# A change to a kernel

A Trainium2 kernel in Tile. Each change is traced through the code before it is run; then its result is given, and at the end why.

## The inputs

From the reference program:

~~~python
D_MODEL = 1024
BATCH = 1
SEQ = 256
DEPTH = 2
CHUNK = 64
Q_BLOCK = 128
N_MIXERS = 2
EPS = 1e-6
MLA_HEADS = 16
MLA_NOPE = 64
MLA_ROPE = 32
MLA_V = 64
MLA_Q_LORA = 384
MLA_KV_LORA = 256
MLA_IN = MLA_Q_LORA + MLA_KV_LORA + MLA_ROPE
ROPE_THETA = 10000.0
SSM_EXPAND = 2
D_INNER = SSM_EXPAND * D_MODEL
SSM_HEADDIM = 64
SSM_HEADS = D_INNER // SSM_HEADDIM
SSM_GROUPS = 4
SSM_HPG = SSM_HEADS // SSM_GROUPS
SSM_STATE = 128
SSM_CONV = 4
SSM_CHUNK = CHUNK
CONV_DIM = D_INNER + 2 * SSM_GROUPS * SSM_STATE
SSM_IN = D_INNER + CONV_DIM + SSM_HEADS
D_FF = 2816
N_EXPERTS = 8
TOP_K = 2
D_EXPERT = 2816
kernel_name = "hybrid_mla_mamba2_moe_adaln_stream"
~~~

The reference program's inputs, by name, type and shape:

~~~text
x: float32 [1, 256, 1024]
c: float32 [1, 1024]
positions: int32 [1, 256]
ada_w: float32 [2, 1024, 6144]
ada_b: float32 [2, 6144]
norm_g: float32 [2, 2, 1024]
mla_w_in: float32 [1, 1024, 672]
mla_q_norm: float32 [1, 384]
mla_kv_norm: float32 [1, 256]
mla_w_uq: float32 [1, 384, 1536]
mla_w_ukv: float32 [1, 256, 2048]
mla_w_out: float32 [1, 1024, 1024]
ssm_w_in: float32 [1, 1024, 5152]
ssm_conv_w: float32 [1, 4, 3072]
ssm_conv_b: float32 [1, 3072]
ssm_dt_bias: float32 [1, 32]
ssm_a_log: float32 [1, 32]
ssm_d: float32 [1, 32]
ssm_norm: float32 [1, 2048]
ssm_w_out: float32 [1, 2048, 1024]
ffn_w_gate: float32 [1, 1024, 2816]
ffn_w_up: float32 [1, 1024, 2816]
ffn_w_down: float32 [1, 2816, 1024]
moe_w_router: float32 [1, 1024, 8]
moe_w_gate: float32 [1, 8, 1024, 2816]
moe_w_up: float32 [1, 8, 1024, 2816]
moe_w_down: float32 [1, 8, 2816, 1024]
final_norm: float32 [1024]
~~~

## The kernel

This version passes the check below. Parts that the changes do not touch are left out, as marked.

~~~python
import math
from contextlib import ExitStack
import numpy as np
import concourse.bass as bass
import concourse.tile as tile
from concourse import mybir
from concourse.bass import ds
from concourse._compat import with_exitstack
F32 = mybir.dt.float32
F32R = mybir.dt.float32r
I32 = mybir.dt.int32
U32 = mybir.dt.uint32
AF = mybir.ActivationFunctionType
ALU = mybir.AluOpType
AX = mybir.AxisListType
PSUM = bass.MemoryType.PSUM
P = 128
S = 256
D = 1024
DC = D // P
EPS = 1e-6
NH, NOPE, ROPE, VD = 16, 64, 32, 64
QL, KVL = 384, 256
DFF = 2816
DI = 2048
SH, SHD, SG, SN = 32, 64, 4, 128
HPG = SH // SG
NE = 8
ATT_SCALE = (NOPE + ROPE) ** -0.5
NEG = -1.0e30
MAGIC = 12582912.0
C_ID, C_V, C_U, C_IOTA, C_FREQ, C_SIGN = 0, 128, 256, 384, 512, 513
NCONST = 514
def const_array():
    a = np.zeros((P, NCONST), np.float32)
    k = np.arange(P)[:, None]
    j = np.arange(P)[None, :]
    a[:, C_ID:C_ID + P] = k == j
    a[:, C_V:C_V + P] = k > j
    a[:, C_U:C_U + P] = k <= j
    a[:, C_IOTA:C_IOTA + P] = j
    freq = (10000.0 ** (-np.arange(0, ROPE, 2) / ROPE)).astype(np.float32)
    a[:, C_FREQ] = freq[np.arange(P) % 16]
    a[:, C_SIGN] = np.where(np.arange(P) % 32 < 16, -1.0, 1.0)
    return a
def rows(ap, n, off=0):
    return bass.AP(tensor=ap.tensor, offset=ap.offset + off, ap=[[P, n], [1, P]])
def bcast(ap, n, off=0, parts=P):
    return bass.AP(tensor=ap.tensor, offset=ap.offset + off, ap=[[0, parts], [1, n]])
@with_exitstack
def body(ctx: ExitStack, tc, x, c, positions, ada_w, ada_b, norm_g,
         mla_w_in, mla_q_norm, mla_kv_norm, mla_w_uq, mla_w_ukv, mla_w_out,
         ssm_w_in, ssm_conv_w, ssm_conv_b, ssm_dt_bias, ssm_a_log, ssm_d, ssm_norm, ssm_w_out,
         ffn_w_gate, ffn_w_up, ffn_w_down,
         moe_w_router, moe_w_gate, moe_w_up, moe_w_down, final_norm, consts, out,
         dbg=None, stop=None):
    nc = tc.nc
    V, A, PE, G, SP = nc.vector, nc.scalar, nc.tensor, nc.gpsimd, nc.sync
    def mark(name, ap):
        if dbg is not None and name in dbg:
            SP.dma_start(dbg[name], ap)
    per = ctx.enter_context(tc.tile_pool(name="per", bufs=1, side="left"))
    rawp = ctx.enter_context(tc.tile_pool(name="rawp", bufs=8, side="left"))
    hlp = ctx.enter_context(tc.tile_pool(name="hlp", bufs=4, side="left"))
    xctx = ctx.enter_context(ExitStack())
    px = xctx.enter_context(tc.tile_pool(name="px", bufs=1, side="right"))
    dctx = ctx.enter_context(ExitStack())
    pd = dctx.enter_context(tc.tile_pool(name="pd", bufs=1, side="right"))
    nrm = dctx.enter_context(tc.tile_pool(name="nrm", bufs=2, side="right"))
    def scoped(ectx, name, bufs=1, side="right"):
        return ectx.enter_context(tc.tile_pool(name=name, bufs=bufs, side=side, reuse_waits="tile"))
    banks = {}
    def psum(ectx, **tags):
        pool = ectx.enter_context(tc.tile_pool(name="ps" + "_".join(tags), bufs=1, space=PSUM, reuse_waits="tile"))
        banks.clear()
        banks.update({t: (pool, t, n) for t, n in tags.items()})
    def pt(tag):
        pool, tag, n = banks[tag]
        return pool.tile([P, 512], F32, tag=tag, name=tag, bufs=n)
    def raw(n):
        t = rawp.tile([P, 2048], F32, tag="raw", name="raw")
        return t[:, :n]
    def load(ap, k):
        n = ap.shape[1]
        t = raw(k * n).rearrange("p (k n) -> p k n", k=k)
        SP.dma_start(t, ap.rearrange("(k p) n -> p k n", p=P))
        return t
    def load8(ap):
        return [load(ap[h * 512:(h + 1) * 512, :], 4) for h in range(2)]
    def hilo(n):
        hi = hlp.tile([P, 1024], F32R, tag="whi", name="whi")
        lo = hlp.tile([P, 1024], F32R, tag="wlo", name="wlo")
        return hi[:, :n], lo[:, :n]
    def split(hi, lo, src):
        A.copy(hi, src)
        V.tensor_sub(lo, src, hi)
    def parts(w):
        k, n = w.shape[1], w.shape[2]
        step = min(k, 1024 // n)
        res = []
        for k0 in range(0, k, step):
            hi, lo = hilo(step * n)
            hi = hi.rearrange("p (k n) -> p k n", k=step)
            lo = lo.rearrange("p (k n) -> p k n", k=step)
            split(hi, lo, w[:, k0:k0 + step, :])
            res += [(hi[:, i, :], lo[:, i, :]) for i in range(step)]
        return res
    def unit8(w, c0, n):
        return parts(w[0][:, :, c0:c0 + n]) + parts(w[1][:, :, c0:c0 + n])
    def cols(ws, sl):
        return [(hi[:, sl], lo[:, sl]) for hi, lo in ws]
    pctx = ctx.enter_context(ExitStack())
    psum(pctx, mm=5, n=2, m=1)
    cT = pd.tile([P, DC], F32, name="cT")
    SP.dma_start(cT, c.rearrange("o (k p) -> p (o k)", p=P))
    cond = pd.tile([P, DC], F32, name="cond")
    A.activation(cond, cT, AF.Silu)
    ones = per.tile([P, P], F32, name="ones")
    g2row = per.tile([P, D], F32, name="g2row")
    V.memset(ones, 1.0)
    eps_t = per.tile([P, 1], F32, name="eps_t")
    V.memset(eps_t, EPS)
    halfpi = per.tile([P, 1], F32, name="halfpi")
    V.memset(halfpi, math.pi / 2)
    cst = per.tile([P, NCONST], F32, name="cst")
    ident = cst[:, C_ID:C_ID + P]
    vecs = pd.tile([P, 3, P], F32, name="vecs")
    vecT = pd.tile([P, 3, P], F32, name="vecT")
    mod = pd.tile([P, 2, 48], F32, name="mod")
    def vec_block(b, n):
        ps = pt("n")
        PE.transpose(ps[:, :n], vecs[:n, b, :], ident[:n, :n])
        V.tensor_copy(vecT[:, b, :n], ps[:, :n])
    def ada_unit(i, u, keep=None, between=None):
        w = load8(ada_w[i, :, u * 512:(u + 1) * 512])
        if between is not None:
            between()
        acc = nrm.tile([P, 512], F32, tag="acc", name="acc") if keep is None else keep
        V.tensor_scalar(acc, w[0][:, 0, :], cond[:, 0:1], None, op0=ALU.mult)
        for k in range(1, DC):
            V.scalar_tensor_tensor(acc, w[k // 4][:, k % 4, :], cond[:, k:k + 1], acc, op0=ALU.mult, op1=ALU.add)
        if keep is not None:
            return
        ps = pt("m")
        for m in range(4):
            PE.matmul(ps[:, m:m + 1], acc[:, m * P:(m + 1) * P], ones[:, 0:1], start=True, stop=True)
        V.tensor_add(mod[:, i, 4 * u:4 * u + 4], ps[:, :4], vecT[:, 0, 48 * i + 4 * u:48 * i + 4 * u + 4])
    gsc = pd.tile([P, 2, 2, DC], F32, name="gsc")
    def make_gsc(i, t):
        sc = mod[:, i, 24 * t + 8:24 * t + 16]
        g = vecT[:, 0, 96 + 16 * i + 8 * t:96 + 16 * i + 8 * t + 8]
        V.scalar_tensor_tensor(gsc[:, i, t, :], sc, 1.0, g, op0=ALU.add, op1=ALU.mult)
    hT_hi = pd.tile([P, DC, S], F32R, name="hT_hi")
    hT_lo = pd.tile([P, DC, S], F32R, name="hT_lo")
    def rstd_of(src, nch, scale):
        ps = pt("n")
        for k in range(nch):
            sq = nrm.tile([P, S], F32, tag="sq", name="sq")
            A.activation(sq, src(k), AF.Square)
            PE.matmul(ps[:, :S], ones, sq, start=(k == 0), stop=(k == nch - 1))
        r = nrm.tile([P, S], F32, tag="rstd", name="rstd")
        A.activation(r, ps[:, :S], AF.Sqrt, bias=eps_t, scale=scale)
        V.reciprocal(r, r)
        return r
    def normmod(i, t):
        r = rstd_of(lambda k: xT[:, k, :], DC, 1.0 / D)
        for k in range(DC):
            g, sh = gsc[:, i, t, k:k + 1], mod[:, i, 24 * t + k:24 * t + k + 1]
            tt = nrm.tile([P, S], F32, tag="tt", name="tt")
            V.scalar_tensor_tensor(tt, xT[:, k, :], g, r, op0=ALU.mult, op1=ALU.mult)
            A.activation(hT_hi[:, k, :], tt, AF.Identity, bias=sh)
            V.scalar_tensor_tensor(hT_lo[:, k, :], tt, sh, hT_hi[:, k, :], op0=ALU.add, op1=ALU.subtract)
    def mm3(ps, pairs, first=True, last=True, skip=False):
        n = len(pairs)
        for i, ((whi, wlo), (ahi, alo)) in enumerate(pairs):
            PE.matmul(ps, whi, ahi, start=(first and i == 0), stop=False, skip_group_check=skip)
            PE.matmul(ps, whi, alo, start=False, stop=False, skip_group_check=skip)
            PE.matmul(ps, wlo, ahi, start=False, stop=(last and i == n - 1), skip_group_check=skip)
    def kouter(regions, act):
        n = len(act)
        for k in range(n):
            for ps, first, ws, sl in regions:
                mm3(ps, [((ws[k][0][:, sl], ws[k][1][:, sl]), act[k])], first=first and k == 0,
                    last=k == n - 1, skip=True)
    def halves(ps, ws):
        return [(ps[:, t * S:(t + 1) * S], t == 0, ws, slice(t * 128, (t + 1) * 128)) for t in range(2)]
    def resid(ps, k, i, t):
        V.scalar_tensor_tensor(xT[:, k, :], ps, mod[:, i, 24 * t + 16 + k:24 * t + 17 + k], xT[:, k, :],
                               op0=ALU.mult, op1=ALU.add)
    xT = px.tile([P, DC, S], F32, name="xT")
    with ExitStack() as ictx:
        x_in = scoped(ictx, "xin").tile([P, 2, D], F32, name="x_in")
        def x_load():
            SP.dma_start(x_in, x[0].rearrange("(j p) d -> p j d", p=P))
        def vec_load():
            SP.dma_start(cst, consts)
            SP.dma_start(vecs[0:96, 0, :], rows(ada_b, 96))
            SP.dma_start(vecs[96:128, 0, :], rows(norm_g, 32))
            SP.dma_start(vecs[0:3, 2, :], rows(mla_q_norm, 3))
            SP.dma_start(vecs[3:5, 2, :], rows(mla_kv_norm, 2))
            SP.dma_start(vecs[5:21, 2, :], rows(ssm_norm, 16))
            vec_block(0, 128)
            vec_block(2, 21)
        ada_unit(0, 0, between=vec_load)
        ada_unit(0, 1, between=x_load)
        for q in range(4):
            ps = pt("n")
            for i in range(4):
                cc, j = 2 * q + i // 2, i % 2
                PE.transpose(ps[:, i * P:(i + 1) * P], x_in[:, j, cc * P:(cc + 1) * P], ident)
            A.copy(xT[:, 2 * q:2 * q + 2, :], ps.rearrange("p (a s) -> p a s", a=2))
        ada_unit(0, 2)
        ada_unit(0, 3)
    make_gsc(0, 0)
    with ExitStack() as lctx:
        mp = scoped(lctx, "mla")
        mctx = lctx.enter_context(ExitStack())
        mi = scoped(mctx, "mlap")
        pos_i = nrm.tile([P, S], I32, tag="sq", name="pos_i")
        SP.dma_start(pos_i, bcast(positions, S))
        ct = mp.tile([P, S], F32, name="ct")
        st = mp.tile([P, S], F32, name="st")
        ang = nrm.tile([P, S], F32, tag="tt", name="ang")
        kk = nrm.tile([P, S], F32, tag="rstd", name="kk")
        V.tensor_copy(ang, pos_i)
        V.tensor_scalar(ang, ang, cst[:, C_FREQ:C_FREQ + 1], None, op0=ALU.mult)
        V.tensor_scalar(kk, ang, 1.0 / (2 * math.pi), None, op0=ALU.mult)
        V.tensor_scalar(kk, kk, MAGIC, None, op0=ALU.add)
        V.tensor_scalar(kk, kk, MAGIC, None, op0=ALU.subtract)
        pieces, rest = [], 2 * math.pi
        for bits in (5, 17, 26, None):
            v = rest if bits is None else math.floor(rest * 2 ** bits) / 2 ** bits
            pieces.append(v)
            rest -= v
        for v in pieces:
            V.scalar_tensor_tensor(ang, kk, -v, ang, op0=ALU.mult, op1=ALU.add)
        V.tensor_scalar(ang, ang, 3.1415925, -3.1415925, op0=ALU.min, op1=ALU.max)
        A.activation(st, ang, AF.Sin)
        V.tensor_scalar(st, st, cst[:, C_SIGN:C_SIGN + 1], None, op0=ALU.mult)
        V.scalar_tensor_tensor(kk, ang, -1.0, ang, op0=ALU.mult, op1=ALU.max)
        A.activation(ct, kk, AF.Sin, bias=halfpi, scale=-1.0)
        mark("ct", ct)
        mark("st", st)
        qT = mp.tile([98, NH, S], F32, name="qT")
        kT = mp.tile([98, NH, S], F32, name="kT")
        G.memset(qT[96:98], 0.0)
        G.memset(qT[96:98, :, 128:192], 1.0)
        G.memset(qT[96:97, :, 128:192], 0.0)
        G.memset(qT[96:97, :, 0:64], 1.0)
        G.memset(kT[96:98], 0.0)
        G.memset(kT[96:98, :, 192:256], NEG)
        G.memset(kT[96:97, :, 192:256], 0.0)
        G.memset(kT[96:97, :, 64:128], NEG)
        normmod(0, 0)
        mark("h", hT_hi.bitcast(F32))
        act = [(hT_hi[:, k, :], hT_lo[:, k, :]) for k in range(DC)]
        wkv = [load(mla_w_in[0, h * 512:(h + 1) * 512, QL:QL + KVL + ROPE], 4) for h in range(2)]
        wq = [load(mla_w_in[0, h * 512:(h + 1) * 512, 0:QL], 4) for h in range(2)]
        ws = []
        for k0, n in ((0, 3), (3, 1), (4, 3), (7, 1)):
            hi, lo = hilo(n * 320)
            hi = hi.rearrange("p (k n) -> p k n", k=n)
            lo = lo.rearrange("p (k n) -> p k n", k=n)
            for d0, s0, m in ((0, 0, 288), (288, 272, 16), (304, 256, 16)):
                split(hi[:, :, d0:d0 + m], lo[:, :, d0:d0 + m], wkv[k0 // 4][:, k0 % 4:k0 % 4 + n, s0:s0 + m])
            ws += [(hi[:, i, :], lo[:, i, :]) for i in range(n)]
        pr = mi.tile([P, 5, S], F32, name="pr")
        ps, ps2 = pt("mm"), pt("mm")
        kouter(halves(ps, ws) + [(ps2[:64, :S], True, ws, slice(256, 320))], act)
        A.copy(pr[:, 3:5, :], ps.rearrange("p (t s) -> p t s", t=2))
        t1 = mi.tile([32, S], F32, name="t1")
        t2 = mi.tile([32, S], F32, name="t2")
        V.tensor_mul(t1, ps2[0:32, :S], ct[0:32, :])
        V.tensor_mul(t2, ps2[32:64, :S], st[32:64, :])
        V.tensor_add(kT[64:96, 0, :], t1, t2)
        for h0, n in ((1, 1), (2, 2), (4, 4), (8, 8)):
            G.tensor_copy(kT[64:96, h0:h0 + n, :], kT[64:96, 0:n, :])
        def latent(k0, n, g0):
            r = rstd_of(lambda k: pr[:, k0 + k, :], n, 1.0 / (n * P))
            hi = mi.tile([P, n, S], F32R, name=f"lat_hi{k0}")
            lo = mi.tile([P, n, S], F32R, name=f"lat_lo{k0}")
            for k in range(n):
                g = vecT[:, 2, g0 + k:g0 + k + 1]
                nt = nrm.tile([P, S], F32, tag="tt", name="nt")
                V.scalar_tensor_tensor(nt, pr[:, k0 + k, :], g, r, op0=ALU.mult, op1=ALU.mult)
                split(hi[:, k, :], lo[:, k, :], nt)
            return [(hi[:, k, :], lo[:, k, :]) for k in range(n)]
        ckv = latent(3, 2, 3)
        ws = parts(wq[0]) + parts(wq[1])
        ps, ps2 = pt("mm"), pt("mm")
        for reg, k in ((ps[:, 0:S], 0), (ps[:, S:2 * S], 1), (ps2[:, 0:S], 2)):
            mm3(reg, list(zip(cols(ws, slice(k * P, (k + 1) * P)), act)))
            A.copy(pr[:, k, :], reg)
        v_sb = mp.tile([P, 2, NH * VD], F32, name="v_sb")
        wh = [load(mla_w_ukv[0, k * P:(k + 1) * P, :], 1)[:, 0, :].rearrange("p (h n) -> p h n", h=NH)
              for k in range(2)]
        for part in range(2):
            ws = []
            for k in range(2):
                hi, lo = hilo(1024)
                split(hi.rearrange("p (h n) -> p h n", h=NH), lo.rearrange("p (h n) -> p h n", h=NH),
                      wh[k][:, :, part * 64:part * 64 + 64])
                ws.append((hi, lo))
            if part == 0:
                for t in range(8):
                    ps = pt("mm")
                    sl = slice(t * 128, (t + 1) * 128)
                    mm3(ps[:, :S], list(zip(cols(ws, sl), ckv)))
# ... lines 309 to 317 left out
        cq = latent(0, 3, 0)
        for b in range(2):
            for i in range(2):
                wh = load(mla_w_uq[0, :, (2 * b + i) * 384:(2 * b + i + 1) * 384], 3)
                wh = wh.rearrange("p k (h n) -> p k h n", h=4)
                hi, lo = hilo(3 * 256)
                hi = hi.rearrange("p (k h n) -> p k h n", k=3, h=4)
                lo = lo.rearrange("p (k h n) -> p k h n", k=3, h=4)
                split(hi, lo, wh[:, :, :, 0:64])
                h0 = b * 8 + i * 4
                for t in range(2):
                    ps = pt("mm")
                    mm3(ps[:, :S], [((hi[:, k, 2 * t:2 * t + 2, :], lo[:, k, 2 * t:2 * t + 2, :]), cq[k])
                                    for k in range(3)])
                    A.copy(qT[0:64, h0 + 2 * t, :], ps[0:64, :S])
                    V.tensor_copy(qT[0:64, h0 + 2 * t + 1, :], ps[64:128, :S])
                hi, lo = hilo(3 * 256)
                hi = hi.rearrange("p (z k h n) -> p z k h n", z=2, k=3, h=4)
                lo = lo.rearrange("p (z k h n) -> p z k h n", z=2, k=3, h=4)
                for zz, d0, m, s0 in ((0, 0, 32, 64), (1, 0, 16, 80), (1, 16, 16, 64)):
                    split(hi[:, zz, :, :, d0:d0 + m], lo[:, zz, :, :, d0:d0 + m], wh[:, :, :, s0:s0 + m])
                sums = []
                for zz, tab in ((0, ct), (1, st)):
                    ps = pt("mm")
                    mm3(ps[:, :S], [((hi[:, zz, k], lo[:, zz, k]), cq[k]) for k in range(3)])
                    tt = mi.tile([P, S], F32, tag=f"qr{zz}", name="qr", bufs=2)
                    V.tensor_mul(tt, ps[:, :S], tab)
                    sums.append(tt)
                V.tensor_add(sums[0], sums[0], sums[1])
                for q in range(4):
                    A.copy(qT[64:96, h0 + q, :], sums[0][32 * q:32 * q + 32, :])
        mark("qT", qT)
        mark("kT", kT)
        mark("v", v_sb)
        mctx.close()
        pctx.close()
        psum(lctx, y=2, sc=2, tp=2, o=1, m=1)
        mw = scoped(lctx, "mlaw", 2)
        wo = load8(mla_w_out[0, :, 0:512]), load8(mla_w_out[0, :, 512:1024])
        oT_hi, oT_lo = hT_hi, hT_lo
        yps = [pt("y") for _ in range(2)]
        for hp in range(NH // 2):
            if hp % 2 == 0:
                ws = parts(wo[0][hp // 4][:, hp % 4:hp % 4 + 2, :])
            ops = pt("o")
            for h2 in range(2):
# ... lines 364 to 367 left out
                mx = mw.tile([P, 2], F32, tag="mx", name="mx")
# ... lines 369 to 371 left out
                pe = mw.tile([P, 384], F32, tag="pe", name="pe", bufs=3)
                sm = mw.tile([P, 2], F32, tag="sm", name="sm")
# ... lines 374 to 383 left out
                pT = mw.tile([P, 384], F32, tag="pT", name="pT", bufs=3)
# ... lines 385 to 388 left out
                PE.matmul(ops[r0:r0 + 64, 128:256], v_sb[:, 0, vs], pT[:, 128:256], start=True, stop=False)
                PE.matmul(ops[r0:r0 + 64, 128:256], v_sb[:, 1, vs], pT[:, 256:384], start=False, stop=True)
            split(oT_hi[:, hp, :], oT_lo[:, hp, :], ops[:, :S])
            kk = hp % 2
            for m in range(4):
                sl = slice(m * P, (m + 1) * P)
                mm3(yps[m // 2][:, (m % 2) * S:(m % 2 + 1) * S],
                    [((ws[kk][0][:, sl], ws[kk][1][:, sl]), (oT_hi[:, hp, :], oT_lo[:, hp, :]))],
                    first=(hp == 0 and m % 2 == 0), last=(hp == NH // 2 - 1), skip=True)
            if hp < 6:
                ada_unit(0, 4 + hp)
        make_gsc(0, 1)
        for m in range(4):
            resid(yps[m // 2][:, (m % 2) * S:(m % 2 + 1) * S], m, 0, 0)
        act = [(oT_hi[:, k, :], oT_lo[:, k, :]) for k in range(DC)]
        for u in range(2):
            ws = unit8(wo[1], u * 256, 256)
            ps = pt("sc")
            for t in range(2):
                mm3(ps[:, t * S:(t + 1) * S], list(zip(cols(ws, slice(t * P, (t + 1) * P)), act)))
            for t in range(2):
                resid(ps[:, t * S:(t + 1) * S], 4 + 2 * u + t, 0, 0)
    mark("x1", xT)
    if stop == "mla":
        return
    with ExitStack() as lctx:
        fw = scoped(lctx, "ffn", 2)
        psum(lctx, y=4, gu=3, m=1)
        banks["n"] = banks["m"]
        normmod(0, 1)
        act = [(hT_hi[:, k, :], hT_lo[:, k, :]) for k in range(DC)]
        yps = [pt("y") for _ in range(4)]
        nsl = (DFF + 511) // 512
        def ffn_gu(s):
            n = min(512, DFF - 512 * s)
            wg = load8(ffn_w_gate[0, :, s * 512:s * 512 + n])
            wu = load8(ffn_w_up[0, :, s * 512:s * 512 + n])
            ahi = fw.tile([P, 4, S], F32R, tag="ahi", name="ahi")
            alo = fw.tile([P, 4, S], F32R, tag="alo", name="alo")
            for u in range(n // 256):
                pg, pu = pt("gu"), pt("gu")
                wgs = unit8(wg, u * 256, 256)
                if s == 0 and u == 0:
                    wus = unit8(wu, u * 256, 256)
                    kouter(halves(pg, wgs) + halves(pu, wus), act)
                else:
                    kouter(halves(pg, wgs), act)
                    wus = unit8(wu, u * 256, 256)
                    kouter(halves(pu, wus), act)
                sg = fw.tile([P, 512], F32, tag="sg", name="sg")
                A.activation(sg, pg, AF.Silu)
                V.tensor_mul(sg, sg, pu)
                a2 = sg.rearrange("p (t s) -> p t s", t=2)
                split(ahi[:, 2 * u:2 * u + 2, :], alo[:, 2 * u:2 * u + 2, :], a2)
            return ahi, alo, n // P
        def ffn_down(s, ahi, alo, nch):
            last = s == nsl - 1
            for u in range(nch // 2):
                r0 = s * 512 + u * 256
                ws = parts(load(ffn_w_down[0, r0:r0 + 256, :], 2))
                for m in range(DC):
                    sl = slice(m * 128, (m + 1) * 128)
                    for k in range(2):
                        kk = 2 * u + k
                        mm3(yps[m // 2][:, (m % 2) * S:(m % 2 + 1) * S],
                            [((ws[k][0][:, sl], ws[k][1][:, sl]), (ahi[:, kk, :], alo[:, kk, :]))],
                            first=(s == 0 and kk == 0 and m % 2 == 0),
                            last=(last and kk == nch - 1), skip=True)
        def last_gate(u):
            acc = nrm.tile([P, 512], F32, tag="acc", name="acc")
            ada_unit(1, u, keep=acc)
            sl = slice((u - 10) * 512, (u - 9) * 512)
            ps = pt("m")
            PE.matmul(ps, ones, acc, start=True, stop=True)
            V.tensor_add(g2row[:, sl], ps, g2row[:, sl])
        SP.dma_start(g2row, bcast(ada_b, D, off=2 * 6 * D - D))
        todo = [(0, 10), (0, 11)] + [(1, u) for u in range(12)]
        prev = None
        for s in range(nsl):
            cur = ffn_gu(s)
            if prev is not None:
                ffn_down(s - 1, *prev)
            prev = cur
# ... lines 472 to 484 left out
    with ExitStack() as lctx:
        psum(lctx, y=4, s=2, **{"in": 2})
# ... lines 487 to 493 left out
        hcol = sp1.tile([32, 4], F32, name="hcol")
        SP.dma_start(hcol[:, 0:1], ssm_dt_bias.rearrange("o h -> h o"))
        SP.dma_start(hcol[:, 1:2], ssm_a_log.rearrange("o h -> h o"))
        d_bc = sp1.tile([P, SH], F32, name="d_bc")
        SP.dma_start(d_bc, bcast(ssm_d, SH))
        vec_block(1, 120)
        dcol = sp1.tile([P, 16], F32, name="dcol")
        dv = d_bc.rearrange("p (c t) -> p c t", t=2)
        V.tensor_copy(dcol[0:64, :], dv[0:64, :, 0])
        V.tensor_copy(dcol[64:128, :], dv[64:128, :, 1])
        A.activation(hcol[:, 2:3], hcol[:, 1:2], AF.Exp)
        V.tensor_scalar(hcol[:, 2:3], hcol[:, 2:3], -1.0, None, op0=ALU.mult)
        vr = sp1.tile([P, P], F32R, name="vr")
        V.tensor_copy(vr, cst[:, C_V:C_V + P])
        onesr = sp1.tile([P, P], F32R, name="onesr")
        V.tensor_copy(onesr, ones)
        umask = cst[:, C_U:C_U + P]
        normmod(1, 0)
        act = [(hT_hi[:, k, :], hT_lo[:, k, :]) for k in range(DC)]
        wr = load(ssm_w_in[0, :, 5120:5152], DC)
        wb = load8(ssm_w_in[0, :, 4096:4608])
        wdt = parts(wr)
        wb0 = unit8(wb, 0, 256)
        ps, psb0 = pt("in"), pt("in")
        kouter(halves(psb0, wb0) + [(ps[:32, :S], True, wdt, slice(0, 32))], act)
        dd = sp2.tile([64, S], F32, name="dd")
        xb = sp2.tile([32, S], F32, name="xb")
        e = sp2.tile([32, S], F32, name="e")
        z = sp2.tile([32, S], F32, name="z")
        w = sp2.tile([32, S], F32, name="w")
        q = sp2.tile([32, S], F32, name="q")
        V.tensor_scalar(xb, ps[:32, :S], hcol[:, 0:1], None, op0=ALU.add)
        V.scalar_tensor_tensor(e, xb, -1.0, xb, op0=ALU.mult, op1=ALU.max)
        A.activation(e, e, AF.Exp, scale=-1.0)
        V.tensor_scalar(z, e, 2.0, None, op0=ALU.add)
# ... lines 529 to 534 left out
        V.scalar_tensor_tensor(q, q, 1.0, z, op0=ALU.add, op1=ALU.mult)
        V.tensor_scalar(xb, xb, 0.0, None, op0=ALU.max)
# ... lines 537 to 539 left out
        dt_tok = sp1.tile([P, 2, 64], F32, name="dt_tok")
# ... lines 541 to 544 left out
        da_hi = sp1.tile([P, 2, SH], F32R, name="da_hi")
        da_lo = sp1.tile([P, 2, SH], F32R, name="da_lo")
        split(da_hi, da_lo, dt_tok[:, :, 32:64])
        tail = sp1.tile([P, SH], F32, name="tail")
# ... lines 549 to 552 left out
        def unit(w, u, evac, ps=None):
            if ps is None:
                ws = unit8(w, u * 256, 256)
                ps = pt("in")
                kouter(halves(ps, ws), act)
            for t in range(2):
                evac(2 * u + t, ps[:, t * S:(t + 1) * S])
        def conv(dst, ps, ch):
            cw = lambda j: vecT[:, 1, 24 * j + ch:24 * j + ch + 1]
            t = sc_.tile([P, S], F32, tag="cv", name="cv")
            A.activation(t, ps, AF.Identity, bias=vecT[:, 1, 96 + ch:97 + ch], scale=cw(3))
            for j in range(1, 4):
                V.scalar_tensor_tensor(t[:, j:], ps[:, :S - j], cw(3 - j), t[:, j:],
                                       op0=ALU.mult, op1=ALU.add)
            A.activation(dst, t, AF.Silu)
        bT = sp2.tile([P, SG, S], F32, name="bT")
        cmT = sp2.tile([P, SG, S], F32, name="cmT")
# ... lines 570 to 576 left out
        cb0 = sp1.tile([P, SG, S], F32, name="cb0")
        cb1 = sp1.tile([P, SG, P], F32, name="cb1")
# ... lines 579 to 587 left out
        def ssm_xdt(g, xg):
            xdt = sw.tile([P, 2, 512], F32, tag="xdt", name="xdt")
            for j in range(2):
                ps = pt("s")
                for t in range(4):
                    PE.transpose(ps[:, t * P:(t + 1) * P], xg[:, t, j * P:(j + 1) * P], ident)
                V.tensor_tensor(xdt[:, j, :].rearrange("p (h d) -> p h d", h=HPG),
                                ps.rearrange("p (h d) -> p h d", h=HPG),
                                dt_tok[:, j, HPG * g:HPG * g + HPG].unsqueeze(2).to_broadcast([P, HPG, SHD]),
                                ALU.mult)
            return xdt
        def ssm_decay(g):
            m0 = sw.tile([P, HPG, S], F32, tag="m0", name="m0", bufs=1)
            m1 = sw.tile([P, HPG, P], F32, tag="m1", name="m1", bufs=1)
            for q in range(2):
                h0 = HPG * g + 4 * q
                for j in range(2):
                    rs = []
                    for z, src in (("h", da_hi), ("l", da_lo)):
                        r = sw.tile([P, 4, P], F32R, tag="r" + z, name="r" + z)
# ... lines 608 to 627 left out
        def ssm_y(g, xg, zg, xdt, m0, m1):
# ... lines 629 to 643 left out
            yhi = sw.tile([P, 4, S], F32R, tag="yhi", name="yhi", bufs=1)
            ylo = sw.tile([P, 4, S], F32R, tag="ylo", name="ylo", bufs=1)
# ... lines 646 to 650 left out
        def ssm_out(g, u, yhi, ylo):
            r0 = g * 512 + u * 256
            ws = parts(load(ssm_w_out[0, r0:r0 + 256, :], 2))
            for m in range(DC):
                sl = slice(m * 128, (m + 1) * 128)
                for k in range(2):
                    kk = 2 * u + k
                    mm3(yps[m // 2][:, (m % 2) * S:(m % 2 + 1) * S],
                        [((ws[k][0][:, sl], ws[k][1][:, sl]), (yhi[:, kk, :], ylo[:, kk, :]))],
                        first=(g == 0 and kk == 0 and m % 2 == 0),
                        last=(g == SG - 1 and kk == 3), skip=True)
        prev = None
        for g in range(SG):
            xg = sw.tile([P, 4, S], F32, tag="xg", name="xg")
            zg = sw.tile([P, 4, S], F32, tag="zg", name="zg")
# ... lines 666 to 694 left out
    x_tok = ep.tile([P, 2, D], F32, name="x_tok")
    wrt = er.tile([P, DC, NE], F32, name="wrt")
    SP.dma_start(wrt, moe_w_router[0].rearrange("(k p) n -> p k n", p=P))
    wrt_hi = er.tile([P, DC, NE], F32R, name="wrt_hi")
    wrt_lo = er.tile([P, DC, NE], F32R, name="wrt_lo")
    split(wrt_hi, wrt_lo, wrt)
    ej = ep.tile([P, 2, S + 2 * NE], F32R, name="ej")
    zero = er.tile([P, 1], F32, name="zero")
# ... lines 703 to 707 left out
    ps = pt("t")
    mm3(ps[:NE, :S], [((wrt_hi[:, k, :], wrt_lo[:, k, :]), (hT_hi[:, k, :], hT_lo[:, k, :])) for k in range(DC)])
    lgT = er.tile([NE, S], F32, name="lgT")
    V.tensor_copy(lgT, ps[:NE, :S])
    lg = er.tile([P, 2, NE], F32, name="lg")
    ps = pt("t")
# ... lines 714 to 717 left out
    htok_hi = ep.tile([P, 2, D], F32R, name="htok_hi")
    htok_lo = ep.tile([P, 2, D], F32R, name="htok_lo")
# ... lines 720 to 726 left out
    top = er.tile([P, 2, 8], F32, name="top")
    tix = er.tile([P, 2, 8], U32, name="tix")
    tif = er.tile([P, 2, 8], F32, name="tif")
    wts = er.tile([P, 2, 4], F32, name="wts")
    m12 = er.tile([P, 2, 2, NE], F32, name="m12")
    sel = ep.tile([P, 2, NE], F32, name="sel")
    gates = ep.tile([P, 2, NE], F32, name="gates")
    pos = ep.tile([P, 2, NE], F32, name="pos")
# ... lines 735 to 753 left out
    ps = pt("t")
# ... lines 755 to 758 left out
    V.tensor_scalar(pos, pos, 1.0, None, op0=ALU.subtract)
# ... lines 760 to 762 left out
    ew = scoped(ctx, "moew", 2, "left")
    def slots(dst, posc):
        for j in range(2):
            V.tensor_scalar(dst[:, j, :], iota, posc(j), None, op0=ALU.is_equal)
    def gather(sel2, n):
        hi = ew.tile([P, 2, DC, P], F32R, tag="xe_hi", name="xe_hi")
        lo = ew.tile([P, 2, DC, P], F32R, tag="xe_lo", name="xe_lo")
        for cc in range(DC):
            ps = pt("t")
            for z, src in ((0, htok_hi), (1, htok_lo)):
                for j in range(2):
                    PE.matmul(ps[:, z * 256:z * 256 + n * P], src[:, j, cc * P:(cc + 1) * P],
                              sel2[:, j, :, :], start=(j == 0), stop=(j == 1))
            A.copy(hi[:, :n, cc, :], ps[:, :n * P].rearrange("p (e s) -> p e s", e=n))
            V.tensor_copy(lo[:, :n, cc, :], ps[:, 256:256 + n * P].rearrange("p (e s) -> p e s", e=n))
        return hi, lo
    SL = ((0, 1024), (1024, 1024), (2048, 768))
    class Expert:
        def __init__(self, wg, wu, wd, pe, gcol, xhi, xlo):
            self.wg, self.wu, self.wd, self.pe, self.gcol = wg, wu, wd, pe, gcol
            self.xhi, self.xlo = xhi, xlo
            self.acc, self.a, self.at = {}, {}, {}
        def prep(self):
            ps = pt("t")
            n = S + 2 * NE
            for j in range(2):
                PE.matmul(ps[:, :n], self.pe[:, j, :], ej[:, j, :], start=(j == 0), stop=(j == 1))
            self.pT = ew.tile([P, S], F32R, tag="peT", name="peT")
            A.copy(self.pT, ps[:, :S])
            self.gs = ew.tile([P, 1], F32, tag="gs", name="gs")
            self.gcol(self.gs, ps[:, S:S + 2 * NE].rearrange("p (z e) -> p z e", z=2))
        def stream(self, which, s):
            w = self.wg if which == "g" else self.wu
            c0, n = SL[s]
            acc = [pt("a") for _ in range(2)]
            for u in range(4):
                wr = load(w[u * 256:u * 256 + 256, c0:c0 + n], 2)
                ws = parts(wr)
                for k in range(2):
                    kk = 2 * u + k
                    self.acc3(acc, n, self.xhi[:, kk, :], self.xlo[:, kk, :], *ws[k],
                              kk == 0, kk == DC - 1)
            self.acc[which, s] = acc
        @staticmethod
        def acc3(banks, n, ahi, alo, whi, wlo, first, last):
            for a, w, f, l in ((ahi, whi, first, False), (ahi, wlo, False, False), (alo, whi, False, last)):
                for b in range((n + 511) // 512):
                    m = min(512, n - 512 * b)
                    PE.matmul(banks[b][:, :m], a, w[:, b * 512:b * 512 + m], start=f, stop=l)
        def silu(self, s):
            n = SL[s][1]
            self.sg = ew.tile([P, 1024], F32, tag="sg", name="sg")
            for b, bank in enumerate(self.acc["g", s]):
                m = min(512, n - 512 * b)
                A.activation(self.sg[:, b * 512:b * 512 + m], bank[:, :m], AF.Silu)
        def mul(self, s):
            n = SL[s][1]
            for b, bank in enumerate(self.acc["u", s]):
                m = min(512, n - 512 * b)
                sl = slice(b * 512, b * 512 + m)
                V.tensor_mul(self.sg[:, sl], self.sg[:, sl], bank[:, :m])
            self.a[s] = self.sg
        def tr(self, s):
            n = SL[s][1] // P
            self.at[s] = []
            for q in range(0, n, 4):
                m = min(4, n - q)
                hi = ew.tile([P, 4, P], F32R, tag="at_hi", name="at_hi")
                lo = ew.tile([P, 4, P], F32R, tag="at_lo", name="at_lo")
# ... lines 832 to 837 left out
        def down(self, s):
            c0, n = SL[s]
            if s == 0:
                self.y = [pt("y") for _ in range(2)]
            for q in range(0, n // P, 2):
                ws = parts(load(self.wd[c0 + q * P:c0 + (q + 2) * P, :], 2))
                for k in range(2):
                    kk = q + k
                    self.acc3(self.y, D, *self.at[s][kk], *ws[k],
                              c0 + kk == 0, c0 // P + kk == DFF // P - 1)
        def scatter(self):
            yg = ew.tile([P, D], F32, tag="sg", name="yg")
            yhi = ew.tile([P, D], F32R, tag="yhi", name="yhi", bufs=1)
            ylo = ew.tile([P, D], F32R, tag="ylo", name="ylo", bufs=1)
# ... lines 852 to 864 left out
    for e in range(NE):
        if e % 2 == 0:
            psel = ew.tile([P, 2, 2, P], F32R, tag="psel", name="psel")
# ... lines 868 to 870 left out
        if e == 0:
# ... lines 872 to 877 left out
            cmx = ep.tile([P, 1], F32, name="cmx")
            cnt_i = ep.tile([P, 1], I32, name="cnt_i")
# ... lines 880 to 885 left out
            fn_row = ep.tile([P, D], F32, name="fn_row")
# ... lines 887 to 919 left out
    with tc.If(count > P):
        pos2 = ep.tile([P, 2, NE], F32, name="pos2")
        V.tensor_scalar(pos2, pos, float(P), None, op0=ALU.subtract)
        ecur = ep.tile([P, 1], F32, name="ecur")
        V.memset(ecur, 0.0)
        with tc.For_i(0, NE, 1) as ei:
            pick = ew.tile([P, NE], F32, tag="pick", name="pick")
            pcur = ew.tile([P, 2, NE + 1], F32, tag="pcur", name="pcur")
            V.tensor_scalar(pick, iota8, ecur, None, op0=ALU.is_equal)
            psel = ew.tile([P, 2, 2, P], F32R, tag="psel", name="psel")
# ... lines 930 to 935 left out
            def gcol(dst, src):
                gm = ew.tile([P, 2, NE], F32, tag="gm", name="gm")
                V.tensor_mul(gm, src, pick.unsqueeze(1).to_broadcast([P, 2, NE]))
                V.reduce_sum(dst, gm, axis=AX.XY)
# ... lines 940 to 954 left out
    ssq = ep.tile([P, 2], F32, name="ssq")
    for j in range(2):
        ot = ew.tile([P, D], F32, tag="sg", name="ot")
# ... lines 958 to 963 left out
_INS = ["x", "c", "positions", "ada_w", "ada_b", "norm_g",
# ... lines 965 to 968 left out
def kernel(**inputs):
# ... lines 970 to 974 left out
    for name, a in given:
        arrays[f"in_{name}_dram"] = a
        args.append(nc.dram_tensor(f"in_{name}_dram", a.shape, mybir.dt.from_np(a.dtype),
                                   kind="ExternalInput").ap())
    args.append(nc.dram_tensor("out_0_dram", (1, S, D), F32, kind="ExternalOutput").ap())
# ... lines 980 to 984 left out
~~~

## The check

Each version is built for the chip and then run in the instruction-level simulator with its race detector on. The run must end, and the outputs must be finite and agree with the reference within bounds. A version can fail by a data race, a semaphore race, a deadlock, NaN or inf, wrong values, a read of memory that it has not written, or a refusal by the build. The simulator fills memory that was never written with NaN and refuses most reads of bytes that still belong to an earlier tile. Tile gives a tile its slot at its first write; tiles of one tag take their slots in the order in which the code first writes them, while other ready work may be reordered; a deadlock over slots is found when the kernel is built.

## Change 1, to the kernel above

~~~diff
--- before.py
+++ after.py
@@ -29,8 +29,8 @@
 ATT_SCALE = (NOPE + ROPE) ** -0.5
 NEG = -1.0e30
 MAGIC = 12582912.0
-C_ID, C_V, C_U, C_IOTA, C_FREQ, C_SIGN = 0, 128, 256, 384, 512, 513
-NCONST = 514
+C_ID, C_V, C_U, C_IOTA, C_ROT, C_FREQ = 0, 128, 256, 384, 512, 640
+NCONST = 641
 def const_array():
     a = np.zeros((P, NCONST), np.float32)
     k = np.arange(P)[:, None]
@@ -41,7 +41,8 @@
     a[:, C_IOTA:C_IOTA + P] = j
     freq = (10000.0 ** (-np.arange(0, ROPE, 2) / ROPE)).astype(np.float32)
     a[:, C_FREQ] = freq[np.arange(P) % 16]
-    a[:, C_SIGN] = np.where(np.arange(P) % 32 < 16, -1.0, 1.0)
+    rot = np.arange(P) ^ 16
+    a[rot, C_ROT + np.arange(P)] = np.where(np.arange(P) % 32 < 16, -1.0, 1.0)
     return a
 def rows(ap, n, off=0):
     return bass.AP(tensor=ap.tensor, offset=ap.offset + off, ap=[[P, n], [1, P]])
@@ -131,25 +132,31 @@
         ps = pt("n")
         PE.transpose(ps[:, :n], vecs[:n, b, :], ident[:n, :n])
         V.tensor_copy(vecT[:, b, :n], ps[:, :n])
-    def ada_unit(i, u, keep=None, between=None):
-        w = load8(ada_w[i, :, u * 512:(u + 1) * 512])
-        if between is not None:
-            between()
-        acc = nrm.tile([P, 512], F32, tag="acc", name="acc") if keep is None else keep
-        V.tensor_scalar(acc, w[0][:, 0, :], cond[:, 0:1], None, op0=ALU.mult)
+    def ada_load(i, u):
+        return load8(ada_w[i, :, u * 512:(u + 1) * 512])
+    def ada_sum(w, acc):
+        A.activation(acc, w[0][:, 0, :], AF.Copy, scale=cond[:, 0:1])
         for k in range(1, DC):
             V.scalar_tensor_tensor(acc, w[k // 4][:, k % 4, :], cond[:, k:k + 1], acc, op0=ALU.mult, op1=ALU.add)
-        if keep is not None:
-            return
+    def ada_unit(i, u, w=None, soon=False):
+        acc = nrm.tile([P, 512], F32, tag="acc", name="acc")
+        ada_sum(ada_load(i, u) if w is None else w, acc)
         ps = pt("m")
         for m in range(4):
-            PE.matmul(ps[:, m:m + 1], acc[:, m * P:(m + 1) * P], ones[:, 0:1], start=True, stop=True)
-        V.tensor_add(mod[:, i, 4 * u:4 * u + 4], ps[:, :4], vecT[:, 0, 48 * i + 4 * u:48 * i + 4 * u + 4])
+            PE.transpose(ps[:, m * P:(m + 1) * P], acc[:, m * P:(m + 1) * P], ident)
+        dst = mod[:, i, 4 * u:4 * u + 4]
+        if soon:
+            V.reduce_sum(dst, ps.rearrange("p (m k) -> p m k", m=4), axis=AX.X)
+        else:
+            for m in range(4):
+                A.activation(acc[:, m * P:(m + 1) * P], ps[:, m * P:(m + 1) * P], AF.Copy,
+                             accum_out=dst[:, m:m + 1])
+        V.tensor_add(dst, dst, vecT[:, 0, 48 * i + 4 * u:48 * i + 4 * u + 4])
     gsc = pd.tile([P, 2, 2, DC], F32, name="gsc")
-    def make_gsc(i, t):
-        sc = mod[:, i, 24 * t + 8:24 * t + 16]
-        g = vecT[:, 0, 96 + 16 * i + 8 * t:96 + 16 * i + 8 * t + 8]
-        V.scalar_tensor_tensor(gsc[:, i, t, :], sc, 1.0, g, op0=ALU.add, op1=ALU.mult)
+    def make_gsc(i, t, k0=0, k1=DC):
+        sc = mod[:, i, 24 * t + 8 + k0:24 * t + 8 + k1]
+        g = vecT[:, 0, 96 + 16 * i + 8 * t + k0:96 + 16 * i + 8 * t + k1]
+        V.scalar_tensor_tensor(gsc[:, i, t, k0:k1], sc, 1.0, g, op0=ALU.add, op1=ALU.mult)
     hT_hi = pd.tile([P, DC, S], F32R, name="hT_hi")
     hT_lo = pd.tile([P, DC, S], F32R, name="hT_lo")
     def rstd_of(src, nch, scale):
@@ -162,9 +169,11 @@
         A.activation(r, ps[:, :S], AF.Sqrt, bias=eps_t, scale=scale)
         V.reciprocal(r, r)
         return r
-    def normmod(i, t):
-        r = rstd_of(lambda k: xT[:, k, :], DC, 1.0 / D)
-        for k in range(DC):
+    def x_rstd():
+        return rstd_of(lambda k: xT[:, k, :], DC, 1.0 / D)
+    def normmod(i, t, r=None, ks=range(DC)):
+        r = x_rstd() if r is None else r
+        for k in ks:
             g, sh = gsc[:, i, t, k:k + 1], mod[:, i, 24 * t + k:24 * t + k + 1]
             tt = nrm.tile([P, S], F32, tag="tt", name="tt")
             V.scalar_tensor_tensor(tt, xT[:, k, :], g, r, op0=ALU.mult, op1=ALU.mult)
@@ -188,36 +197,68 @@
         V.scalar_tensor_tensor(xT[:, k, :], ps, mod[:, i, 24 * t + 16 + k:24 * t + 17 + k], xT[:, k, :],
                                op0=ALU.mult, op1=ALU.add)
     xT = px.tile([P, DC, S], F32, name="xT")
-    with ExitStack() as ictx:
-        x_in = scoped(ictx, "xin").tile([P, 2, D], F32, name="x_in")
-        def x_load():
-            SP.dma_start(x_in, x[0].rearrange("(j p) d -> p j d", p=P))
-        def vec_load():
-            SP.dma_start(cst, consts)
-            SP.dma_start(vecs[0:96, 0, :], rows(ada_b, 96))
-            SP.dma_start(vecs[96:128, 0, :], rows(norm_g, 32))
-            SP.dma_start(vecs[0:3, 2, :], rows(mla_q_norm, 3))
-            SP.dma_start(vecs[3:5, 2, :], rows(mla_kv_norm, 2))
-            SP.dma_start(vecs[5:21, 2, :], rows(ssm_norm, 16))
-            vec_block(0, 128)
-            vec_block(2, 21)
-        ada_unit(0, 0, between=vec_load)
-        ada_unit(0, 1, between=x_load)
+    act = [(hT_hi[:, k, :], hT_lo[:, k, :]) for k in range(DC)]
+    with ExitStack() as lctx:
+        mp = scoped(lctx, "mla")
+        mctx = lctx.enter_context(ExitStack())
+        mi = scoped(mctx, "mlap")
+        def win_load(k0, n):
+            return load(mla_w_in[0, k0 * P:(k0 + n) * P, :], n)
+        aw = {0: ada_load(0, 0)}
+        SP.dma_start(cst[:, 0:P], consts[:, 0:P])
+        SP.dma_start(vecs[0:96, 0, :], rows(ada_b, 96))
+        SP.dma_start(vecs[96:128, 0, :], rows(norm_g, 32))
+        SP.dma_start(vecs[0:3, 2, :], rows(mla_q_norm, 3))
+        SP.dma_start(vecs[3:5, 2, :], rows(mla_kv_norm, 2))
+        SP.dma_start(vecs[5:21, 2, :], rows(ssm_norm, 16))
+        x_in = load(x[0], 2)
+        aw[2] = ada_load(0, 2)
+        win = [win_load(0, 3)]
+        aw[1] = ada_load(0, 1)
+        aw[3] = ada_load(0, 3)
+        win += [win_load(3, 3), win_load(6, 2)]
+        pos_i = nrm.tile([P, S], I32, tag="sq", name="pos_i")
+        SP.dma_start(pos_i, bcast(positions, S))
+        SP.dma_start(cst[:, P:], consts[:, P:])
+        vec_block(0, 128)
+        vec_block(2, 21)
+        ada_unit(0, 0, aw[0], soon=True)
         for q in range(4):
             ps = pt("n")
             for i in range(4):
                 cc, j = 2 * q + i // 2, i % 2
                 PE.transpose(ps[:, i * P:(i + 1) * P], x_in[:, j, cc * P:(cc + 1) * P], ident)
             A.copy(xT[:, 2 * q:2 * q + 2, :], ps.rearrange("p (a s) -> p a s", a=2))
-        ada_unit(0, 2)
-        ada_unit(0, 3)
-    make_gsc(0, 0)
-    with ExitStack() as lctx:
-        mp = scoped(lctx, "mla")
-        mctx = lctx.enter_context(ExitStack())
-        mi = scoped(mctx, "mlap")
-        pos_i = nrm.tile([P, S], I32, tag="sq", name="pos_i")
-        SP.dma_start(pos_i, bcast(positions, S))
+        r = x_rstd()
+        ada_unit(0, 2, aw[2], soon=True)
+        make_gsc(0, 0, 0, 4)
+        normmod(0, 0, r, range(4))
+        ps_kv, ps_rq, ps_q = pt("mm"), pt("mm"), pt("mm")
+        def win_parts(k):
+            hi, lo = hilo(672)
+            split(hi, lo, win[k // 3][:, k % 3, :])
+            return hi, lo
+        def win_regions(ws):
+            kv = halves(ps_kv, None)
+            kv = [(ps, f, slice(QL + sl.start, QL + sl.stop)) for ps, f, _, sl in kv]
+            rq = [(ps_rq[:, 0:S], True, slice(2 * P, 3 * P)), (ps_rq[:32, S:2 * S], False, slice(QL + KVL, QL + KVL + ROPE))]
+            qq = [(ps_q[:, 0:S], True, slice(0, P)), (ps_q[:, S:2 * S], False, slice(P, 2 * P))]
+            return kv, rq, qq
+        def win_mm(k, w, regions):
+            for ps, f, sl in regions:
+                mm3(ps, [((w[0][:, sl], w[1][:, sl]), act[k])], first=f and k == 0, last=k == DC - 1, skip=True)
+        kv, rq, qq = win_regions(None)
+        for k in range(4):
+            win_mm(k, win_parts(k), kv + rq + qq)
+        ada_unit(0, 1, aw[1], soon=True)
+        ada_unit(0, 3, aw[3], soon=True)
+        make_gsc(0, 0, 4, 8)
+        normmod(0, 0, r, range(4, 8))
+        mark("h", hT_hi.bitcast(F32))
+        ws = [win_parts(k) for k in range(4, 8)]
+        for reg in (kv, rq, qq):
+            for k in range(4, 8):
+                win_mm(k, ws[k - 4], reg)
         ct = mp.tile([P, S], F32, name="ct")
         st = mp.tile([P, S], F32, name="st")
         ang = nrm.tile([P, S], F32, tag="tt", name="ang")
@@ -236,7 +277,6 @@
             V.scalar_tensor_tensor(ang, kk, -v, ang, op0=ALU.mult, op1=ALU.add)
         V.tensor_scalar(ang, ang, 3.1415925, -3.1415925, op0=ALU.min, op1=ALU.max)
         A.activation(st, ang, AF.Sin)
-        V.tensor_scalar(st, st, cst[:, C_SIGN:C_SIGN + 1], None, op0=ALU.mult)
         V.scalar_tensor_tensor(kk, ang, -1.0, ang, op0=ALU.mult, op1=ALU.max)
         A.activation(ct, kk, AF.Sin, bias=halfpi, scale=-1.0)
         mark("ct", ct)
@@ -251,30 +291,20 @@
         G.memset(kT[96:98, :, 192:256], NEG)
         G.memset(kT[96:97, :, 192:256], 0.0)
         G.memset(kT[96:97, :, 64:128], NEG)
-        normmod(0, 0)
-        mark("h", hT_hi.bitcast(F32))
-        act = [(hT_hi[:, k, :], hT_lo[:, k, :]) for k in range(DC)]
-        wkv = [load(mla_w_in[0, h * 512:(h + 1) * 512, QL:QL + KVL + ROPE], 4) for h in range(2)]
-        wq = [load(mla_w_in[0, h * 512:(h + 1) * 512, 0:QL], 4) for h in range(2)]
-        ws = []
-        for k0, n in ((0, 3), (3, 1), (4, 3), (7, 1)):
-            hi, lo = hilo(n * 320)
-            hi = hi.rearrange("p (k n) -> p k n", k=n)
-            lo = lo.rearrange("p (k n) -> p k n", k=n)
-            for d0, s0, m in ((0, 0, 288), (288, 272, 16), (304, 256, 16)):
-                split(hi[:, :, d0:d0 + m], lo[:, :, d0:d0 + m], wkv[k0 // 4][:, k0 % 4:k0 % 4 + n, s0:s0 + m])
-            ws += [(hi[:, i, :], lo[:, i, :]) for i in range(n)]
         pr = mi.tile([P, 5, S], F32, name="pr")
-        ps, ps2 = pt("mm"), pt("mm")
-        kouter(halves(ps, ws) + [(ps2[:64, :S], True, ws, slice(256, 320))], act)
-        A.copy(pr[:, 3:5, :], ps.rearrange("p (t s) -> p t s", t=2))
-        t1 = mi.tile([32, S], F32, name="t1")
-        t2 = mi.tile([32, S], F32, name="t2")
-        V.tensor_mul(t1, ps2[0:32, :S], ct[0:32, :])
-        V.tensor_mul(t2, ps2[32:64, :S], st[32:64, :])
-        V.tensor_add(kT[64:96, 0, :], t1, t2)
-        for h0, n in ((1, 1), (2, 2), (4, 4), (8, 8)):
-            G.tensor_copy(kT[64:96, h0:h0 + n, :], kT[64:96, 0:n, :])
+        A.copy(pr[:, 3:5, :], ps_kv.rearrange("p (t s) -> p t s", t=2))
+        A.copy(pr[:, 2, :], ps_rq[:, 0:S])
+        A.copy(pr[:, 0:2, :], ps_q.rearrange("p (t s) -> p t s", t=2))
+        def rope(src, n):
+            tr = mi.tile([P, S], F32, tag="tr", name="tr", bufs=2)[:n]
+            t1 = mi.tile([P, S], F32, tag="t1", name="t1", bufs=2)[:n]
+            t2 = mi.tile([P, S], F32, tag="t2", name="t2", bufs=2)[:n]
+            A.copy(tr, src)
+            ps = pt("mm")
+            PE.matmul(ps[:n, :S], cst[:n, C_ROT:C_ROT + n], tr, start=True, stop=True)
+            V.tensor_mul(t1, tr, ct[:n, :])
+            V.tensor_mul(t2, ps[:n, :S], st[:n, :])
+            return t1, t2
         def latent(k0, n, g0):
             r = rstd_of(lambda k: pr[:, k0 + k, :], n, 1.0 / (n * P))
             hi = mi.tile([P, n, S], F32R, name=f"lat_hi{k0}")
@@ -286,11 +316,10 @@
                 split(hi[:, k, :], lo[:, k, :], nt)
             return [(hi[:, k, :], lo[:, k, :]) for k in range(n)]
         ckv = latent(3, 2, 3)
-        ws = parts(wq[0]) + parts(wq[1])
-        ps, ps2 = pt("mm"), pt("mm")
-        for reg, k in ((ps[:, 0:S], 0), (ps[:, S:2 * S], 1), (ps2[:, 0:S], 2)):
-            mm3(reg, list(zip(cols(ws, slice(k * P, (k + 1) * P)), act)))
-            A.copy(pr[:, k, :], reg)
+        t1, t2 = rope(ps_rq[:32, S:2 * S], 32)
+        V.tensor_add(kT[64:96, 0, :], t1, t2)
+        for h0, n in ((1, 1), (2, 2), (4, 4), (8, 8)):
+            G.tensor_copy(kT[64:96, h0:h0 + n, :], kT[64:96, 0:n, :])
         v_sb = mp.tile([P, 2, NH * VD], F32, name="v_sb")
         wh = [load(mla_w_ukv[0, k * P:(k + 1) * P, :], 1)[:, 0, :].rearrange("p (h n) -> p h n", h=NH)
               for k in range(2)]
@@ -331,21 +360,16 @@
                                     for k in range(3)])
                     A.copy(qT[0:64, h0 + 2 * t, :], ps[0:64, :S])
                     V.tensor_copy(qT[0:64, h0 + 2 * t + 1, :], ps[64:128, :S])
-                hi, lo = hilo(3 * 256)
-                hi = hi.rearrange("p (z k h n) -> p z k h n", z=2, k=3, h=4)
-                lo = lo.rearrange("p (z k h n) -> p z k h n", z=2, k=3, h=4)
-                for zz, d0, m, s0 in ((0, 0, 32, 64), (1, 0, 16, 80), (1, 16, 16, 64)):
-                    split(hi[:, zz, :, :, d0:d0 + m], lo[:, zz, :, :, d0:d0 + m], wh[:, :, :, s0:s0 + m])
-                sums = []
-                for zz, tab in ((0, ct), (1, st)):
-                    ps = pt("mm")
-                    mm3(ps[:, :S], [((hi[:, zz, k], lo[:, zz, k]), cq[k]) for k in range(3)])
-                    tt = mi.tile([P, S], F32, tag=f"qr{zz}", name="qr", bufs=2)
-                    V.tensor_mul(tt, ps[:, :S], tab)
-                    sums.append(tt)
-                V.tensor_add(sums[0], sums[0], sums[1])
+                hi, lo = hilo(3 * 128)
+                hi = hi.rearrange("p (k h n) -> p k h n", k=3, h=4)
+                lo = lo.rearrange("p (k h n) -> p k h n", k=3, h=4)
+                split(hi, lo, wh[:, :, :, 64:96])
+                ps = pt("mm")
+                mm3(ps[:, :S], [((hi[:, k], lo[:, k]), cq[k]) for k in range(3)])
+                t1, t2 = rope(ps[:, :S], P)
+                V.tensor_add(t1, t1, t2)
                 for q in range(4):
-                    A.copy(qT[64:96, h0 + q, :], sums[0][32 * q:32 * q + 32, :])
+                    A.copy(qT[64:96, h0 + q, :], t1[32 * q:32 * q + 32, :])
         mark("qT", qT)
         mark("kT", kT)
         mark("v", v_sb)
@@ -400,7 +424,6 @@
         make_gsc(0, 1)
         for m in range(4):
             resid(yps[m // 2][:, (m % 2) * S:(m % 2 + 1) * S], m, 0, 0)
-        act = [(oT_hi[:, k, :], oT_lo[:, k, :]) for k in range(DC)]
         for u in range(2):
             ws = unit8(wo[1], u * 256, 256)
             ps = pt("sc")
@@ -416,7 +439,6 @@
         psum(lctx, y=4, gu=3, m=1)
         banks["n"] = banks["m"]
         normmod(0, 1)
-        act = [(hT_hi[:, k, :], hT_lo[:, k, :]) for k in range(DC)]
         yps = [pt("y") for _ in range(4)]
         nsl = (DFF + 511) // 512
         def ffn_gu(s):
@@ -456,7 +478,7 @@
                             last=(last and kk == nch - 1), skip=True)
         def last_gate(u):
             acc = nrm.tile([P, 512], F32, tag="acc", name="acc")
-            ada_unit(1, u, keep=acc)
+            ada_sum(ada_load(1, u), acc)
             sl = slice((u - 10) * 512, (u - 9) * 512)
             ps = pt("m")
             PE.matmul(ps, ones, acc, start=True, stop=True)
@@ -509,7 +531,6 @@
         V.tensor_copy(onesr, ones)
         umask = cst[:, C_U:C_U + P]
         normmod(1, 0)
-        act = [(hT_hi[:, k, :], hT_lo[:, k, :]) for k in range(DC)]
         wr = load(ssm_w_in[0, :, 5120:5152], DC)
         wb = load8(ssm_w_in[0, :, 4096:4608])
         wdt = parts(wr)
~~~

### Trace

**Step 1. The hunks in order.**
- Constants: C_SIGN goes; C_ROT = 512..639, C_FREQ = 640, NCONST = 641.
- const_array: a signed permutation at C_ROT.
- ada: `ada_load`, `ada_sum` (Copy with scale on ScalarE), `ada_unit` by four transposes into bank `m`, then a reduce or four `accum_out` copies; `make_gsc` and `normmod` take ranges.
- Head: the xin pool goes; x_in and all of mla_w_in pass through `raw` (8 slots); pos_i (tag `sq`) is loaded earlier; `ps_kv`, `ps_rq`, `ps_q` use tag `mm`.
- Trigonometry: the sign multiply goes. The old projection blocks go; `rope` has tags tr, t1, t2.
- q rope: one hilo of 384 columns. `act` is defined once; `last_gate` uses `ada_sum`.

**Step 2. Rotation.** `a[rot, C_ROT + m]` with rot = m^16 gives lhsT[m^16, m] = sign(m), so out[m] = sign(m)·in[m^16]. For m = 0 this is −in[16]; for m = 16, +in[0]; for m = 127, +in[111]. The old form was swapped weight columns (80 first, then 64) times st with sign −1 below 16: the same product. For n = 32, m^16 stays under 32, so `cst[:n, C_ROT:C_ROT+n]` is closed. The q rows are 32h+n and the frequency is indexed p % 16, so ct and st line up.

**Step 3. Ada arithmetic.** Before: out[p] = sum over k of acc[k, mP+p]. Now ps[p, mP+k] = acc[k, mP+p], summed over k by `reduce_sum(dst, ... m=4, axis=AX.X)` to [P,4], or by `accum_out` per block. The four transposes fill 512 fp32, exactly one bank; none accumulates, so clearing bits is harmless, as the Trainium skill (PSUM) says of packed transposes. In the slow form, ScalarE overwrites acc block m from PSUM after the transposes that read acc; Tile tracks that write-after-read. VectorE then adds vecT in place, after the accum writes to dst.

**Step 4. Operand legality.** Is Copy with a [P,1] scale allowed? The Trainium skill (ScalarE) gives scale as an immediate or per-partition pointer and an accumulator output; the tables page says Copy's id gets its own operand handling without detailing it. A small doubt stays. `V.tensor_mul(t1, tr, ct[:n])` has both SBUF inputs starting at partition 0. `t2` has one PSUM input. `tensor_add` of t1 and t2 has both at 0. All the new PSUM writers are TensorE.

**Step 5. First reads.** `ident` needs cst[:, 0:P], loaded before the transposes. The C_FREQ and C_ROT columns come from `cst[:, P:]`, coded before ang and rope. vecs rows 0..127 of block 0 and 0..20 of block 2 are filled before `vec_block`. `make_gsc(0,0,0,4)` reads mod 8..11, from unit 2; normmod k 0..3 reads shift 0..3, from unit 0. The second half reads 12..15 (unit 3) and 4..7 (unit 1), both written just above. All names are written in time.

**Step 6. Weight indices.** win has 3, 3 and 2 chunks: k=0 → win[0][0], k=5 → win[1][2], k=7 → win[2][1]. 3·672 = 2016 ≤ 2048; x_in takes 2·1024 = 2048. Columns: kv 384..511 and 512..639, rq 256..383 and 640..671, q 0..127 and 128..255. That is QL, KVL and ROPE exactly. pr[3:5], pr[2] and pr[0:2] receive them in the order `latent` expects.

**Step 7. Accumulation bits.** In each bank only region 0 at k=0 has start; it clears all four quadrants. Region 1's first matmul follows without start, finds clear bits and overwrites. For ps_rq, region 1 is 32 partitions, inside the cleared quadrants. k=1..3 and 4..7 add; `last=k == DC - 1`. Each of the three groups has its own bank; five `mm` banks leave two for rope and more once released.

**Step 8. hilo slots.** k=0..3 take the four whi/wlo slots in turn. `ws = [win_parts(k) for k in range(4, 8)]` needs all four alive at once: four exist, and each earlier one is released by its own matmuls. Their hT inputs come from ScalarE and VectorE, not from a later hilo. No cycle.

**Step 9. raw slots.** In order: aw0 2, x_in 1, aw2 2, win0 1, aw1 2, total 8. aw3 takes two after `ada_sum(aw[0])`; win(3,3) one after the x transposes; win(6,2) one after `ada_sum(aw[2])`. None of these releasers reads a tile still waiting for a slot: aw0, x_in, aw2 and cond are resident.

**Step 10. pos_i on tag sq.** It precedes the sq tiles of `x_rstd`, and its DMA is written after win(6,2). Is there a cycle: sq → pos_i → win(6,2) → ada_sum(aw[2]) → sq on ScalarE? The pos_i DMA depends on no slot but a free sq slot, so it is ready work and may be placed ahead of the stalled load; nothing forces SP program order. Then pos_i holds one slot until `V.tensor_copy(ang, pos_i)`, after both normmods. With slots taken from a free pool, the eight sq tiles cycle through the other slot, each released by its matmul. A strict alternation would have closed a cycle, but pool allocation does not alternate.

**Step 11. Other nrm tags.** r holds one rstd slot through the second normmod; kk takes the other and latent's r follows r's release. tt is consumed per chunk. acc is released by transposes or copies. Bank `n` has two slots and bank `m` one, each evacuated before reuse.

**Step 12. Space, in bytes per partition.** per 7264 (cst 2592 padded), rawp 65536, hlp 32768: 105568. px 8192, pd 20032, nrm 10240: total 144032. mla 43008 and mlap 5120 + 10240 + 6144 = 21504: 208544 against about 212,800 (about 208 KiB). It fits by about 4,300. Later phases grow by 512 from cst; the SSM pools are partly left out, so that total cannot be formed.

**Step 13. act and last_gate.** oT is hT, so a single `act` over the same tiles names the same bytes in MLA, FFN and SSM. `ada_sum(ada_load(1, u), acc)` does what keep did. The callers in the attention loop use positional (0, 4+hp), still valid. MLA banks y2 sc2 tp2 o1 m1 make 8.

**Step 14. Forecast.** No certain fault emerges. The riskiest new access is pos_i held in tag `sq` across `x_rstd`; it is closed by the free second slot and by `V.tensor_copy(ang, pos_i)`, which needs no sq tile. Remaining doubts are Copy with a pointer scale and the space of unseen phases. A pass is expected.

Verdict before the run: it passes the check (chance of passing: 82 in 100).

### Result

The version passed the check.

## Why change 1 passed

A near version read memory that it had not written, or went out of bounds:

~~~text
RuntimeError: Attempt to read data for sbuf tensor vecT_89 (id: 14) accessed memory that's uninitialized
~~~

From that version to this one:

~~~diff
--- before.py
+++ after.py
@@ -207,6 +207,4 @@
         aw = {0: ada_load(0, 0)}
         SP.dma_start(cst[:, 0:P], consts[:, 0:P])
-        x_in = load(x[0], 2)
-        aw[2] = ada_load(0, 2)
         SP.dma_start(vecs[0:96, 0, :], rows(ada_b, 96))
         SP.dma_start(vecs[96:128, 0, :], rows(norm_g, 32))
@@ -214,4 +212,6 @@
         SP.dma_start(vecs[3:5, 2, :], rows(mla_kv_norm, 2))
         SP.dma_start(vecs[5:21, 2, :], rows(ssm_norm, 16))
+        x_in = load(x[0], 2)
+        aw[2] = ada_load(0, 2)
         win = [win_load(0, 3)]
         aw[1] = ada_load(0, 1)
@@ -221,4 +221,6 @@
         SP.dma_start(pos_i, bcast(positions, S))
         SP.dma_start(cst[:, P:], consts[:, P:])
+        vec_block(0, 128)
+        vec_block(2, 21)
         ada_unit(0, 0, aw[0], soon=True)
         for q in range(4):
@@ -229,6 +231,4 @@
             A.copy(xT[:, 2 * q:2 * q + 2, :], ps.rearrange("p (a s) -> p a s", a=2))
         r = x_rstd()
-        vec_block(0, 128)
-        vec_block(2, 21)
         ada_unit(0, 2, aw[2], soon=True)
         make_gsc(0, 0, 0, 4)
~~~

The easiest place to break is the first read of `vecT`. `ada_unit(0, 0, aw[0], soon=True)` ends in `V.tensor_add(dst, dst, vecT[...])`, whose slice for i=0, u=0 is columns 0..3 of block 0. The only printed writer of that block is `V.tensor_copy(vecT[:, b, :n], ps[:, :n])` inside `vec_block`. In this version `vec_block(0, 128)` stands before that call, so Tile records a read after a write. `vec_block` itself reads `ident` and `vecs`, whose loads stand above it.

The near version had `vec_block(0, 128)` and `vec_block(2, 21)` after `r = x_rstd()`, so the first bias add preceded any write of `vecT`. Its message names `vecT_89` as uninitialized. It does not name the instruction; the add of `ada_unit(0, 0)` is the likely reader, being the only printed read of `vecT` before those calls.

The deciding rule comes from the language's dependency tracking and the message: Tile orders accesses as traced and cannot make a read wait for a write that the code places later. In the kernel before the change, `between=vec_load` ran both `vec_block` calls inside the first `ada_unit`, ahead of its add.

The trace in hindsight. The outcome was right, but the risk that the near run exposes was not closed line by line. Step 5 came nearest: it checked that `vecs` is filled before `vec_block` and that `mod` is written before `make_gsc`, then said "All names are written in time" without placing `vec_block(0, 128)` before the `vecT` read in `ada_unit(0, 0)`.

Step 14 is loose in "which needs no sq tile": `V.tensor_copy(ang, pos_i)` reads `pos_i`, itself tagged `sq`, and only needs no further `sq` slot. The space total recounts: 144032 + 43008 + 21504 = 208544, leaving about 4,300.

Step 10 rested on free-pool slot choice; the pass settles that this build found no deadlock. It also settles that the check accepts Copy with a pointer scale and the unseen phases' space. Chip behaviour: not run.

To carry over. When setup calls are reordered around a helper, open the helper and place every tile it reads, such as a bias added in its last line, after that tile's first write in code order.
